# A change to a kernel

A Trainium2 kernel in raw Bass. Each change is traced through the code before it is run; then its result is given, and at the end why.

## The inputs

From the reference program:

~~~python
D_MODEL = 1024
BATCH = 1
SEQ = 1024
DEPTH = 1
MIX_WIDTH = D_MODEL // 2
HG_KEY_DIM = 128
HG_HEADS = MIX_WIDTH // HG_KEY_DIM
HG_VAL_DIM = MIX_WIDTH // HG_HEADS
HG_KEY_WIDTH = HG_HEADS * HG_KEY_DIM
HG_WIDTH = HG_HEADS * HG_VAL_DIM
HG_CHUNK = 64
DIFF_HEAD_DIM = 64
DIFF_HEADS = MIX_WIDTH // (2 * DIFF_HEAD_DIM)
DIFF_QK_WIDTH = DIFF_HEADS * 2 * DIFF_HEAD_DIM
DIFF_V_WIDTH = DIFF_HEADS * 2 * DIFF_HEAD_DIM
Q_BLOCK = 128
IN_WIDTH = 2 * HG_KEY_WIDTH + 2 * HG_WIDTH + 2 * DIFF_QK_WIDTH + 2 * DIFF_V_WIDTH + 2 * D_MODEL
RMS_EPS = 1e-6
kernel_name = "hybrid_hgrn2_diffattn_gated_block"
_drawn_inputs = setup_inputs
def setup_inputs(seed: int = 0) -> dict:
    key = jax.random.key(seed)
    ks = jax.random.split(key, 20)
    f32 = jnp.float32
    n = lambda k, shape, s: jax.random.normal(k, shape, f32) * s
    return {
        "x": n(ks[0], (BATCH, SEQ, D_MODEL), 1.0),
        "c": n(ks[1], (BATCH, D_MODEL), 1.0),
        "w_ada": n(ks[2], (DEPTH, D_MODEL, 3 * D_MODEL), D_MODEL ** -0.5),
        "b_ada": n(ks[3], (DEPTH, 3 * D_MODEL), 0.01),
        "g_pre": 1.0 + n(ks[4], (DEPTH, D_MODEL), 0.02),
        "g_post": 1.0 + n(ks[5], (DEPTH, D_MODEL), 0.02),
        "w_in": n(ks[6], (DEPTH, D_MODEL, IN_WIDTH), D_MODEL ** -0.5),
        "lb_logits": n(ks[7], (DEPTH + 1, HG_KEY_WIDTH), 0.5),
        "hg_norm_gain": 1.0 + n(ks[8], (DEPTH, HG_WIDTH), 0.02),
        "lambda_q1": n(ks[9], (DEPTH, DIFF_HEAD_DIM), 0.1),
        "lambda_k1": n(ks[10], (DEPTH, DIFF_HEAD_DIM), 0.1),
        "lambda_q2": n(ks[11], (DEPTH, DIFF_HEAD_DIM), 0.1),
        "lambda_k2": n(ks[12], (DEPTH, DIFF_HEAD_DIM), 0.1),
        "diff_norm_gain": 1.0 + n(ks[13], (DEPTH, DIFF_V_WIDTH), 0.02),
        "w_branch_a": n(ks[14], (DEPTH, HG_WIDTH, D_MODEL), HG_WIDTH ** -0.5),
        "w_branch_b": n(ks[15], (DEPTH, DIFF_V_WIDTH, D_MODEL), DIFF_V_WIDTH ** -0.5),
        "w_out": n(ks[16], (DEPTH, D_MODEL, D_MODEL), D_MODEL ** -0.5),
    }
def setup_inputs(seed=0):
    import zlib
    import numpy as np
    out = dict(_drawn_inputs(seed))
    spreads = {}
    factors = {'b_ada': 3.826,
     'g_pre': 3.243,
     'g_post': 13.595,
     'hg_norm_gain': 31.342,
     'lambda_q1': 27.691,
     'lambda_k1': 41.558,
     'lambda_k2': 37.352,
     'diff_norm_gain': 38.007,
     'lambda_q2': 8.0}
    for name, (base, spread) in spreads.items():
        noise = np.random.default_rng([zlib.crc32(name.encode()), seed]).standard_normal(out[name].shape)
        drawn = base * np.exp(spread * noise) if base else spread * noise
        out[name] = __import__('jax').numpy.asarray(drawn.astype(out[name].dtype))
    for name, factor in factors.items():
        out[name] = (out[name] * factor).astype(out[name].dtype)
    return out
~~~

## The kernel

This version passes the check below. Parts that the changes do not touch are left out, as marked.

~~~python
from contextlib import ExitStack
import numpy as np
import concourse.bass as bass
from concourse import mybir
ALU = mybir.AluOpType
ACT = mybir.ActivationFunctionType
AX_X = mybir.AxisListType.X
F32 = mybir.dt.float32
F32R = mybir.dt.float32r
I32 = mybir.dt.int32
P = 128
D = 1024
S = 1024
KT = D // P
NT = S // P
HALF = 512
HEADS = 4
MIX = 512
LEVELS = [1, 2, 4, 8, 16, 32, 64]
EPS = 1e-6
# ... lines 21 to 25 left out
RS = 2.0 ** -12
# ... lines 27 to 32 left out
GROUPS = 4 * (HEADS + 2)
PROD = 7
STEPS = GROUPS * PROD
ROUND = 4 * PROD
PAIRS_OUT = NT // 2
END = STEPS + PAIRS_OUT * PROD
M1, M2, M6, M5, M7, M3, M4 = range(PROD)
# ... lines 40 to 48 left out
def use(n):
    return n - 6
# ... lines 51 to 60 left out
def act_reads(n):
    return sum((m % PROD) in COPIED for m in range(n + 1))
def dve_reads(n):
    return sum((m % PROD) in ADDED for m in range(2 * PROD, n + 1))
# ... lines 65 to 119 left out
    return before(u, [k for k, e in BANK_Y.items() if e == "act"])
def y_dve(u):
    return before(u, [k for k, e in BANK_Y.items() if e == "dve"])
# ... lines 123 to 130 left out
def build(nc, x, c, w_ada, b_ada, g_pre, g_post, w_in, lb_logits, hg_norm_gain, lambda_q1, lambda_k1,
          lambda_q2, lambda_k2, diff_norm_gain, w_branch_a, w_branch_b, w_out, out):
    ctx = ExitStack()
    with ctx:
        BLOCK = 4096
        START = SCRATCH + 128
        def block_at(name, at, n=1, dt=F32, shape=None):
            return nc.alloc_sbuf_tensor_at(name, shape or [P, int(n * 1024)], dt, offset=START + int(at * BLOCK))
# ... lines 139 to 148 left out
        xq = [[block_at(f"xq{kh}{th}", 44 + 4 * kh + 2 * th, 2) for th in range(2)] for kh in range(2)]
# ... lines 150 to 187 left out
        wb_raw = [block_at(f"wb_raw{z}", 28 + z / 2, 0.5) for z in range(2)]
        wb_hi = [block_at(f"wb_hi{z}", 29 + z / 2, 0.5, F32R) for z in range(2)]
        wb_lo = [block_at(f"wb_lo{z}", 52 + z / 2, 0.5, F32R) for z in range(2)]
        wo_12 = block_at("wo_12", 24, 2)
        wo_22 = block_at("wo_22", 30, 2)
# ... lines 193 to 198 stand in the diff
        def small(name, n, dt=F32):
            t = nc.alloc_sbuf_tensor_at(name, [P, n], dt, offset=small_at[0])
            small_at[0] += 4 * ((n + 7) // 8 * 8)
            return t
        ident = small("ident", P)
# ... lines 204 to 208 left out
        def col(n):
            used[0] += n
            return cols[:, used[0] - n:used[0]]
        c_col, b_mod, b_gate = col(KT), col(2 * KT), col(KT)
        pre_col, post_col = col(KT), col(KT)
        gain_a, gain_b, lb_raw = col(HEADS), col(HEADS), col(2 * HEADS)
        VECS = used[0]
        vec_cols = cols[:, 0:VECS]
        c_sig, c_silu, gate_col = col(KT), col(KT), col(KT)
        mod_b, mod_1, mod_s = col(KT), col(KT), col(KT)
        mod_both = cols[:, used[0] - 3 * KT:used[0] - KT].rearrange("p (z e) -> p z e", z=2)
        b_both = b_mod.rearrange("p (z e) -> p z e", z=2)
        lb_diff, lb, one_less_lb = col(HEADS), col(HEADS), col(HEADS)
        ss_x, r_x = col(NT), col(NT)
# ... lines 223 to 229 stand in the diff
        sp = ctx.enter_context(nc.psum_tensor("sp", [P, 2, 1024], F32))
        bx = ctx.enter_context(nc.psum_tensor("bx", [P, HALF], F32))
        by = ctx.enter_context(nc.psum_tensor("by", [P, HALF], F32))
        def sem(name):
            return ctx.enter_context(nc.semaphore(name))
# ... lines 235 to 238 left out
        s_xl = [sem(f"s_xl{n}") for n in range(NT)]
# ... lines 240 to 263 left out
        s_wsum = sem("s_wsum")
        s_wlo = sem("s_wlo")
        s_first = sem("s_first")
        s_proj = sem("s_proj")
        s_pja = sem("s_pja")
        s_pjd = sem("s_pjd")
# ... lines 270 to 301 left out
        s_agd = sem("s_agd")
        s_gpr = sem("s_gpr")
        s_gps = sem("s_gps")
        s_gp = sem("s_gp")
        s_gb = sem("s_gb")
# ... lines 307 to 315 stand in the diff
        out_v = out[0]
        nc_ok = nc.allow_non_contiguous_dma(reason="columns of small vectors")
        ctx.enter_context(nc_ok)
        block = ctx.enter_context(nc.Block())
        mod_bank = sp[:, 1, HALF:2 * HALF]
        br_banks = [by, bx, sp[:, 1, 0:HALF], sp[:, 1, HALF:2 * HALF]]
        first_banks = [[by[:, :], bx[:, :]], [pj[0][:, :], pj[1][:, :]],
# ... lines 323 to 325 left out
        def part(t, n):
            return t[:, n * HALF:(n + 1) * HALF]
# ... lines 328 to 332 left out
        def y_tile(j, kh, t):
            v = y_all[:, :].rearrange("p (k n) -> p k n", k=KT)
            return v[:, 4 * kh:4 * kh + 4, (t + 4 * j) * P:(t + 4 * j + 1) * P]
        def in_four(t):
            return t.rearrange("p (k n) -> p k n", k=4)
# ... lines 338 to 346 left out
        def _(sp_):
            def load_w(g):
                for m in range(4):
                    j, kh = divmod(m, 2)
                    name, n = tile_of(g, j)
                    base = BASE[name] + P * n
                    sp_.dma_start(w_raw[g % 2][m][:, :].rearrange("p (k n) -> p k n", k=4),
                                  w_in_v[:, 4 * kh:4 * kh + 4, base:base + P]).then_inc(s_wq[g % 2][m], 16)
            def load_wb(m):
                b, mm = divmod(m, KT)
                if m >= 2:
                    sp_.wait_ge(s_wblo, m - 1)
                src = (w_branch_a if b == 0 else w_branch_b)[0].rearrange("(k p) n -> p k n", p=P)
                sp_.dma_start(wb_raw[m % 2][:, :].rearrange("p (k n) -> p k n", k=HEADS),
                              src[:, :, mm * P:(mm + 1) * P]).then_inc(s_wb[m % 2], 16)
            def load_half(g, kh):
                for j in range(2):
                    name, n = tile_of(g, j)
                    base = BASE[name] + P * n
                    sp_.dma_start(w_raw[g][2 * j + kh][:, :].rearrange("p (k n) -> p k n", k=4),
                                  w_in_v[:, 4 * kh:4 * kh + 4, base:base + P]).then_inc(s_wq[g][2 * j + kh], 16)
            w_mod = w_ada[0, :, 0:2 * D].rearrange("k (z f) -> k z f", z=2)
            for half in range(2):
                for t in range(4 * half, 4 * half + 4):
                    sp_.dma_start(x_in[:, t * D:(t + 1) * D], x_v[t * P:(t + 1) * P, :]).then_inc(s_xl[t], 16)
                load_half(half, 0)
            for p, (a, b) in enumerate(PIECES):
                for kk in range(KT):
                    if p == 2 and kk == 0:
                        sp_.wait_ge(s_acc, KT)
# ... lines 377 to 380 left out
            for n, t in enumerate((lambda_q1, lambda_k1, lambda_q2, lambda_k2)):
                sp_.dma_start(lam_in[:, n, :], t.to_broadcast([P, 64])).then_inc(s_lam, 16)
            for g in range(2, GROUPS):
                sp_.wait_ge(s_wlo, 6 if g == 2 else use(PROD * (g - 1)))
                load_w(g)
                if g == 3:
                    sp_.wait_ge(s_bl, 16)
                    sp_.wait_ge(s_t4, 1)
                    sp_.wait_ge(s_t3, 1)
                    for kk in range(KT):
                        if kk >= 4:
                            sp_.wait_ge(s_agd, kk - 3)
                        sp_.dma_start(ada_g[kk % 4][:, :],
                                      w_ada[0, kk * P:(kk + 1) * P, 2 * D:3 * D]).then_inc(s_agl[kk % 4], 16)
                r, pair = divmod(g, 4)
                if pair == 3 and 1 <= r <= HEADS:
                    sp_.wait_ge(s_oah, 2 * r)
                    sp_.dma_start(o_dram[0][r - 1], oa[:, :]).then_inc(s_kept[0], 16)
                if pair == 1 and 2 <= r <= HEADS + 1:
                    sp_.wait_ge(s_obh, 2 * (r - 1))
                    sp_.dma_start(o_dram[1][r - 2], ob[:, :]).then_inc(s_kept[1], 16)
            for b in range(2):
                sp_.wait_ge(s_kept[b], 16 * HEADS)
            sp_.wait_ge(s_wlo, use(PROD * (GROUPS - 1)))
            load_wb(0)
            load_wb(1)
            sp_.wait_ge(s_proj, use(STEPS - PROD + M1) + 1)
            for h in range(HEADS):
                sp_.dma_start(o_raw[0][h][:, :], o_dram[0][h]).then_inc(s_or[0], 16)
            sp_.wait_ge(s_proj, use(STEPS - PROD + M5) + 1)
            for h in range(HEADS):
                sp_.dma_start(o_raw[1][h][:, :], o_dram[1][h]).then_inc(s_or[1], 16)
            def load_wo(n, dst, kh, nh):
                src = w_out[0, kh * HALF:(kh + 1) * HALF, nh * HALF:(nh + 1) * HALF].rearrange("(k p) n -> p k n", p=P)
                sp_.dma_start(in_four(dst[:, :]), src).then_inc(s_wo[n], 16)
            def load_res(i):
                t, j = divmod(i, 2)
                sp_.dma_start(res[i % 4][:, :], x_v[(t + 4 * j) * P:(t + 4 * j + 1) * P, :]).then_inc(s_xr[i % 4], 16)
            sp_.wait_ge(s_olo[0], HEADS)
            load_wo(0, b_raw[M1], 0, 0)
            for m in range(2, 2 * KT):
                load_wb(m)
                if m == 2:
                    sp_.wait_ge(s_proj, use(STEPS - 1) + 1)
                    load_wo(1, wo_12, 0, 1)
                if m == 3:
                    sp_.wait_ge(s_wlo, use(STEPS - 1) + 1)
                    load_wo(2, wo_22, 1, 1)
                if m == 10:
                    sp_.wait_ge(s_unit["br"], 16)
                    load_wo(3, b_raw[M2], 1, 0)
            sp_.wait_ge(s_ysum, 2 * KT)
            for i in range(4):
                load_res(i)
            for i in range(NT - 1):
                t, j = divmod(i, 2)
                sp_.wait_ge(s_fin, i + 1)
                sp_.dma_start(out_v[(t + 4 * j) * P:(t + 4 * j + 1) * P, :], rows_o[t % 2][j][:, :]).then_inc(s_out[t % 2], 16)
                if i + 4 < NT:
                    load_res(i + 4)
# ... lines 441 to 447 stand in the diff
        N_IDENT = 10 + 1
        N_CONST = 10 + 2 + 6 + 6
        @block.gpsimd
        def _(pool):
            def select(view, pattern, base, mult, fill, op=ALU.is_ge):
                pool.affine_select(out=view, in_=view, compare_op=op, fill=fill, base=base,
                                   pattern=pattern, channel_multiplier=mult).then_inc(s_const, 1)
# ... lines 455 to 468 left out
            def combine(dst, a, b, op):
                if sums[0]:
                    pool.wait_ge(s_wsum, sums[0])
                pool.tensor_tensor(dst[:, :], a[:, :], b[:, :], op).then_inc(s_wsum, 1)
                sums[0] += 1
                pool.wait_ge(s_wsum, sums[0])
            def ring_free(v):
                if v >= 4:
                    pool.wait_ge(s_proj, ring_at(v))
            def high(v, raw):
                pool.tensor_copy(w_hi[slot(v)][:, :], raw[:, :]).then_inc(s_whi, 1)
            def low(v, g, raw):
# ... lines 481 to 484 left out
                pool.tensor_tensor(w_lo[slot(v)][:, :], raw[:, :], w_hi[slot(v)][:, :].bitcast(F32),
                                   ALU.subtract).then_inc(s_wlo, 1)
# ... lines 487 to 490 left out
            def first_sum(g):
                for e in (0, 2):
                    pool.wait_ge(s_wq[g % 2][e], 16 * (g // 2 + 1))
                combine(w_raw[g % 2][2], w_raw[g % 2][0], w_raw[g % 2][2], ALU.subtract)
            def weights(g, m):
                a11, a12, a21, a22 = w_raw[g % 2]
# ... lines 497 to 505 left out
                elif m == M6:
                    s2 = w_sum[slot(v)]
                    pool.wait_ge(s_wq[g % 2][3], 16 * (g // 2 + 1))
                    pool.wait_ge(s_wlo, v)
# ... lines 510 to 516 left out
                else:
                    if m == M3:
                        combine(a12, a12, a21, ALU.add)
                    ring_free(v)
                    split(v, g, {M5: a11, M7: a21, M3: a12, M4: a22}[m])
            for v in range(8):
                kh, j = divmod(v, 4)
                ring_free(v)
                pool.wait_ge(s_wq[j // 2][2 * (j % 2) + kh], 16)
                split(v, 0, w_raw[j // 2][2 * (j % 2) + kh])
            first_sum(2)
            for g in range(2, GROUPS):
                for m in range(PROD):
                    weights(g, m)
                if g + 1 < GROUPS:
                    first_sum(g + 1)
            def wb_low(m):
# ... lines 534 to 537 left out
                pool.tensor_tensor(wb_lo[z][:, :], wb_raw[z][:, :], wb_hi[z][:, :].bitcast(F32),
                                   ALU.subtract).then_inc(s_wblo, 1)
            for m in range(2 * KT):
                wb_low(m)
            def combine_y(dst, a, b, op):
                pool.wait_ge(s_wsum, sums[0])
                pool.tensor_tensor(dst, a, b, op).then_inc(s_wsum, 1)
                sums[0] += 1
                pool.wait_ge(s_wsum, sums[0])
            def low_y(v, raw):
                ring_free(v)
                pool.wait_ge(s_whj, act_highs(v) + 1)
                pool.tensor_tensor(in_four(w_lo[slot(v)][:, :]), raw, in_four(w_hi[slot(v)][:, :].bitcast(F32)),
                                   ALU.subtract).then_inc(s_wlo, 1)
            def first_sum_y(t):
                pool.wait_ge(s_ysum, KT)
                combine_y(y_tile(1, 0, t), y_tile(0, 0, t), y_tile(1, 0, t), ALU.subtract)
            s2 = in_four(y_sum[:, :])
            def second_sum_y(t):
                pool.wait_ge(s_ysum, 2 * KT)
                pool.wait_ge(s_unit["br"], 4 * KT)
                combine_y(s2, y_tile(1, 1, t), y_tile(1, 0, t), ALU.subtract)
            first_sum_y(0)
            for t in range(PAIRS_OUT):
                a11, a12, a21, a22 = [y_tile(j, kh, t) for j in range(2) for kh in range(2)]
                v = use(STEPS + PROD * t)
                low_y(v + M1, a11)
# ... lines 565 to 570 stand in the diff
                combine_y(a12, a12, a22, ALU.subtract)
                low_y(v + M5, a11)
                low_y(v + M7, a21)
# ... lines 574 to 586 stand in the diff
                name, h, n = u
                if name in BANK_X:
                    if x_act(u):
                        pe.wait_ge(s_xa, x_act(u))
                elif name in BANK_Y:
                    if y_act(u):
# ... lines 593 to 595 left out
                if name == "qk":
                    i = n
                    pe.wait_ge(s_pja, act_reads(at_product(h, 2, M4)))
                    pe.wait_ge(s_pjd, dve_reads(at_product(h, 3, M3)))
# ... lines 600 to 611 left out
                if name == "tr":
                    i, half = divmod(n, 2)
# ... lines 614 to 623 left out
                elif name in ("vt", "dvt"):
                    if name == "vt" and h == 0:
                        pe.wait_ge(s_pja, 5 + n)
                    else:
                        pe.wait_ge(s_pjd, dve_reads(at_product(h, 1 if name == "vt" else 2, M3 if n else M2)))
# ... lines 629 to 631 left out
                elif name == "lev":
                    if n == 0:
                        pe.wait_ge(s_f, 2 * h + 2)
                        pe.wait_ge(s_pja, act_reads(at_product(h, 0, M4)))
                        if h:
                            pe.wait_ge(s_pjd, dve_reads(at_product(h, 0, M7)))
# ... lines 638 to 661 left out
                elif name == "o":
                    pe.wait_ge(s_yd, y_dve(("st", h, 1)) + 1)
                    for cc in range(4 * n, 4 * n + 4):
                        cs = slice(cc * P, (cc + 1) * P)
                        dst = by[:, (cc % 4) * P:(cc % 4 + 1) * P]
# ... lines 667 to 831 left out
        def _(act):
# ... lines 833 to 855 left out
            def affine(e):
                kh, th, kk = e // 8, e // 4 % 2, e % 4
# ... lines 858 to 861 left out
            def block_high(e):
                kh, th, kk = e // 8, e // 4 % 2, e % 4
# ... lines 864 to 915 left out
            def event(n):
# ... lines 917 to 939 left out
                else:
                    name, e = tile_of(g, 1)
                    dst = home(g, 1, 0)
# ... lines 943 to 991 left out
            def weight_high(n):
                g, m = divmod(n, PROD)
                a11, a12, a21, a22 = w_raw[g % 2]
# ... lines 995 to 1007 left out
            def exps(h, i):
# ... lines 1009 to 1013 left out
                for m in range(2):
# ... lines 1015 to 1018 left out
                    dst = p0[i % 2] if m == 0 else p1
                    act.activation(dst[:, 0:w], sp[:, m, 0:w], ACT.Exp, bias=nm[:, 2 * (i % 2) + m:2 * (i % 2) + m + 1],
                                   scale=0.125, accum_out=den[:, 2 * (i % 2) + m:2 * (i % 2) + m + 1]).then_inc(s_exp, 1)
            def unit(u):
# ... lines 1023 to 1051 left out
                elif name == "ssa":
                    act.wait_ge(s_unit["ssa"], 2 * h + n + 1)
                    act.activation(part(rms, n), by[:, :], ACT.Copy, scale=UP * RS / P, bias=EPS * RS).then_inc(s_ya, 1)
                elif name == "ssb":
# ... lines 1056 to 1058 left out
                    act.activation(sig[:, :], bx[:, :], ACT.Copy, scale=UP * RS / P, bias=EPS * RS).then_inc(s_xa, 1)
            def o_high(b):
                act.wait_ge(s_or[b], 16 * HEADS)
                act.wait_ge(s_proj, use(STEPS - PROD + (M2 if b == 0 else M7)) + 1)
# ... lines 1063 to 1074 left out
            for m in range(2 * PROD, SLOTS + 2):
# ... lines 1076 to 1088 left out
                for h, e in recurrence(m, GATEA_AT, GATEA_0):
                    if h == 0:
                        act.wait_ge(s_pja, 8)
                        gate_sig(gate_a, 1 - e)
                    elif e == 0:
                        act.wait_ge(s_pjd, dve_reads(at_product(h, 1, M7)))
                        gate_sig(gate_a, 1)
                    else:
                        act.wait_ge(s_pja, act_reads(at_product(h, 1, M4)))
                        gate_sig(gate_a, 0)
                for h, e in attention(m, GATEB_AT):
                    if h and e == 0:
                        act.wait_ge(s_obh, 2 * h)
                    if e == 0:
                        act.wait_ge(s_pjd, dve_reads(at_product(h, 3, M7)))
                        gate_sig(gate_b, 1)
                    else:
                        act.wait_ge(s_pja, act_reads(at_product(h, 3, M4)))
# ... lines 1107 to 1109 left out
                g, x = divmod(n, PROD)
                if z == 1 and x == 0 and g > 4 * (HEADS + 1):
                    for p, j, half in ((M2, 0, 0), (M7, 1, 1), (M3, 0, 1)):
                        merge_gate(g - 1, p, j, half)
                if z == 1 and x in (1, 2, 3, 4) and 4 * (HEADS + 1) <= g < GROUPS:
                    merge_gate(g - 4, *((M2, 0, 0), (M4, 1, 0), (M7, 1, 1), (M3, 0, 1))[x - 1])
# ... lines 1116 to 1127 left out
                if m in SUM_HIGH_AT:
                    e = SUM_HIGH_AT[m]
                    if e == M6:
                        act.wait_ge(s_t2, 4)
                    elif e == M5:
                        act.wait_ge(s_t1, 4)
                    elif e == M7:
# ... lines 1135 to 1141 left out
                if m == 2 * (STEPS - PROD + M2 + 3):
                    o_high(0)
                if m == 2 * (STEPS - PROD + M7 + 2):
                    o_high(1)
                if m in (SLOTS - 10, SLOTS - 8):
                    wb_high((m - SLOTS + 10) // 2)
            def y_high(n):
                g, m = divmod(n, PROD)
                t = g - GROUPS
                v = use(n)
                a11, a12, a21, a22 = [y_tile(j, kh, t) for j in range(2) for kh in range(2)]
# ... lines 1153 to 1160 stand in the diff
                if n % 2 == 0 and 2 <= n < 4 * KT - 2:
                    wb_high(n // 2 + 1)
                if n == 6:
                    act.wait_ge(s_olo[0], HEADS)
                    act.wait_ge(s_wo[0], 16)
                    sum_high(M1, b_raw[M1])
                if n == 10:
                    act.wait_ge(s_olo[1], HEADS)
                    act.wait_ge(s_t1, 5)
                    sum_high(M5, b_raw[M5])
                if n == 18:
                    act.wait_ge(s_t2, 5)
                    act.wait_ge(s_unit["br"], 16)
                    sum_high(M6, b_raw[M4])
                    act.wait_ge(s_gb, 1)
                    act.activation(gp_row[:, 0:HALF], pj[0][:, :], ACT.Copy)
                    act.activation(gp_row[:, HALF:D], pj[1][:, :], ACT.Copy).then_inc(s_gpr, 1)
                if n == 20:
                    act.wait_ge(s_wo[3], 16)
                    sum_high(M2, b_raw[M2])
                if n == 24:
# ... lines 1182 to 1190 stand in the diff
                act.activation(r_o[:, i:i + 1], r_o[:, i:i + 1], ACT.Sqrt, scale=RS_HALF * RS_HALF).then_inc(s_rsqo, 1)
            y_high(STEPS + M2)
            act.wait_ge(s_unit["br"], 4 * KT)
            sum_high(M3, wo_22)
            for n in range(STEPS, END):
                t, x = divmod(n - STEPS, PROD)
                if n > STEPS:
                    event(n - 1)
                if n + 2 < END:
                    y_high(n + 2)
                if t == 0 and x == 1:
                    act.wait_ge(s_t3, 2)
                    sum_high(M7, b_raw[M7])
                if t == 0 and x == 2:
                    sum_high(M4, b_raw[M4])
                if t and x == 0:
# ... lines 1207 to 1220 stand in the diff
        @block.vector
        def _(dve):
            seq = [0]
            def then(ins):
                seq[0] += 1
                ins.then_inc(s_dv, 1)
                dve.wait_ge(s_dv, seq[0])
# ... lines 1228 to 1230 left out
            dve.tensor_tensor(lb_diff, lb_raw[:, 0:HEADS], lb_raw[:, HEADS:2 * HEADS], ALU.subtract).then_inc(s_lb, 1)
            dve.wait_ge(s_sigc, 1)
            then(dve.tensor_tensor(c_silu, c_col, c_sig, ALU.mult))
            dve.tensor_scalar(gain_a, gain_a, RS_HALF, None, ALU.mult)
            dve.tensor_scalar(gain_b, gain_b, (1.0 - LAM_INIT) * RS_HALF, None, ALU.mult).then_inc(s_gain, 1)
            def norm(half):
                dve.wait_ge(s_ssx, 4 * half + 4)
                ts = slice(4 * half, 4 * half + 4)
                then(dve.tensor_scalar(ss_x[:, ts], ss_x[:, ts], RS / D, EPS * RS, ALU.mult, ALU.add))
                dve.reciprocal(r_x[:, ts], ss_x[:, ts]).then_inc(s_rx, 1)
            def scale_x(t):
                x_t = x_in[:, t * D:(t + 1) * D]
                dve.tensor_scalar(x_t, x_t, r_x[:, t:t + 1], None, ALU.mult).then_inc(s_xna, 1)
            def add_ada(p, kk):
# ... lines 1245 to 1248 left out
                if kk == 0:
                    dve.tensor_scalar(part_acc, ada[p][kk][:, :], c_silu[:, 0:1], None, ALU.mult).then_inc(s_acc, 1)
                else:
                    dve.wait_ge(s_acc, KT * p + kk)
                    dve.scalar_tensor_tensor(out=part_acc, in0=ada[p][kk][:, :], scalar=c_silu[:, kk:kk + 1], in1=part_acc,
                                             op0=ALU.mult, op1=ALU.add).then_inc(s_acc, 1)
            def mod_piece(p):
# ... lines 1256 to 1258 left out
                then(dve.tensor_tensor(mod_both[:, :, a:b], psum[:, :, a:b], b_both[:, :, a:b], ALU.add))
                dve.scalar_tensor_tensor(out=mod_s[:, a:b], in0=mod_1[:, a:b], scalar=1.0, in1=pre_col[:, a:b], op0=ALU.add,
                                         op1=ALU.mult).then_inc(s_mod, 1)
            LO_OF = ((M1, M7), (M2, M3))
            def block_low(e):
                kh, th, kk = e // 8, e // 4 % 2, e % 4
                m = LO_OF[kh][th]
                dve.wait_ge(s_bh, e + 1)
                dve.tensor_tensor(part(b_lo[m], kk), part(xq[kh][th], kk), part(b_hi[m], kk).bitcast(F32),
                                  ALU.subtract).then_inc(s_bl, 1)
# ... lines 1269 to 1301 left out
            for kk in range(4):
                dve.tensor_tensor(part(b_raw[M5], kk), part(xq[0][1], kk), part(xq[0][0], kk), ALU.subtract).then_inc(s_t1, 1)
# ... lines 1304 to 1307 left out
            for kk in range(4):
                dve.tensor_tensor(part(b_raw[M6], kk), part(xq[1][1], kk), part(b_raw[M5], kk), ALU.subtract).then_inc(s_t2, 1)
            dve.wait_ge(s_t2, 4)
            dve.tensor_tensor(b_raw[M4][:, :], xq[1][0][:, :], b_raw[M6][:, :], ALU.subtract).then_inc(s_t4, 1)
            dve.wait_ge(s_proj, 4)
            dve.tensor_tensor(b_raw[M7][:, :], xq[1][1][:, :], xq[0][1][:, :], ALU.subtract).then_inc(s_t3, 1)
            def sum_low(m, raw):
                dve.wait_ge(s_bhi[m], 1)
                dve.tensor_tensor(b_lo[m][:, :], raw[:, :], b_hi[m][:, :].bitcast(F32), ALU.subtract).then_inc(s_blo[m], 1)
# ... lines 1317 to 1319 left out
            def event(n):
# ... lines 1321 to 1326 left out
                if g >= GROUPS:
# ... lines 1328 to 1331 left out
                    dve.wait_ge(s_proj, use(n) + 1)
                    dve.wait_ge(s_pja, act_reads({M2: n - 1, M7: n - 1, M3: n - 3}[m]))
# ... lines 1334 to 1379 left out
            def unit(u):
# ... lines 1381 to 1389 left out
                elif name == "lev":
                    dve.wait_ge(s_unit["lev"], 8 * h + n + 1)
                    if n == 0:
                        if h:
                            dve.wait_ge(s_unit["o"], 2 * h)
                        for z in range(2):
                            zp = slice(64 * z, 64 * z + 64)
                            dst = sc[zp, :].rearrange("p (c t) -> p c t", c=NT)[:, :, 64 * z:64 * z + 64]
                            src = by[zp, :].rearrange("p (c t) -> p c t", c=NT)
                            eye = ident[zp, 64 * z:64 * z + 64].rearrange("p (a t) -> p a t", a=1)
                            ins = dve.tensor_tensor(dst, src, eye.to_broadcast([64, NT, 64]), ALU.mult)
                        ins.then_inc(s_yd, 1)
                        dve.tensor_tensor(q[:, :], q[:, :], f[:, :], ALU.mult).then_inc(s_upd, 1)
                    else:
# ... lines 1404 to 1409 left out
                        if g == 64:
                            dst = sc[0:64, :].rearrange("p (c s j) -> p c s j", c=NT, s=2)[:, :, 1, :]
                            ins = dve.tensor_copy(dst, by[0:64, :].rearrange("p (c j) -> p c j", c=NT))
                        else:
                            for z in range(2):
                                zp = slice(64 * z, 64 * z + 64)
                                dst = sc[zp, :].rearrange("p (c y b s j) -> p c y b s j", c=NT, y=2, s=2, j=g)[:, :, z, :, 1, :]
                                mask = masks[n - 1][zp, 32 * z:32 * z + 32].bitcast(I32).rearrange("p (a b j) -> p a b j", a=1, j=g)
                                src = by[zp, 0:NT * 32].rearrange("p (c b j) -> p c b j", c=NT, j=g)
# ... lines 1419 to 1422 left out
                elif name == "st":
# ... lines 1424 to 1428 left out
                    for cc in range(4 * n, min(4 * n + 4, NT - 1)):
                        dst, src = st[:, cc * P:(cc + 1) * P], by[:, (cc % 4) * P:(cc % 4 + 1) * P]
                        if cc == 0:
                            ins = dve.tensor_copy(dst, src)
                        else:
                            ins = dve.scalar_tensor_tensor(out=dst, in0=st[:, (cc - 1) * P:cc * P], scalar=f128_[:, cc:cc + 1],
# ... lines 1435 to 1452 left out
            def combine(h, i):
# ... lines 1454 to 1457 left out
                dve.scalar_tensor_tensor(out=p0[i % 2][:, 0:w], in0=p0[i % 2][:, 0:w], scalar=rden[:, 0:1], in1=p1[:, 0:w],
                                         op0=ALU.mult, op1=ALU.add).then_inc(s_comb, 1)
            def finish(o, root, gain, gate, done):
                then(dve.tensor_tensor(o, o, root, ALU.mult))
                dve.scalar_tensor_tensor(out=o, in0=o, scalar=gain, in1=gate, op0=ALU.mult, op1=ALU.mult).then_inc(done, 1)
            def o_low(b):
                for h in range(HEADS):
                    dve.wait_ge(s_ohi[b], h + 1)
                    if h == 0:
                        dve.wait_ge(s_proj, use(STEPS - PROD + (M6 if b == 0 else M3)) + 1)
                    cut = slice(h * S, (h + 1) * S)
                    dve.tensor_tensor(o_lo[b][:, cut], o_raw[b][h][:, :], o_hi[b][:, cut].bitcast(F32),
                                      ALU.subtract).then_inc(s_olo[b], 1)
            for m in range(2 * PROD, SLOTS + 2):
# ... lines 1472 to 1500 left out
                if m in range(30, 54, 3):
                    kk = (m - 30) // 3
                    dve.wait_ge(s_agl[kk % 4], 16 * (kk // 4 + 1))
                    if kk == 0:
                        dve.tensor_scalar(acc_g[:, :], ada_g[0][:, :], c_silu[:, 0:1], None, ALU.mult).then_inc(s_agd, 1)
                    else:
                        dve.wait_ge(s_agd, kk)
                        dve.scalar_tensor_tensor(out=acc_g[:, :], in0=ada_g[kk % 4][:, :], scalar=c_silu[:, kk:kk + 1],
                                                 in1=acc_g[:, :], op0=ALU.mult, op1=ALU.add).then_inc(s_agd, 1)
# ... lines 1510 to 1521 left out
                if m == 54:
                    dve.wait_ge(s_gps, 1)
                    then(dve.tensor_tensor(gate_col, bx[:, 0:KT], b_gate, ALU.add))
                    dve.tensor_tensor(gate_col, gate_col, post_col, ALU.mult).then_inc(s_gp, 1)
                if m == 2 * (STEPS - PROD + M6 + 3):
                    o_low(0)
            o_low(1)
            def combine_w(m, a, b, done):
                dve.tensor_tensor(b_raw[m][:, :], a[:, :], b[:, :], ALU.subtract).then_inc(done, 1)
            def low_w(m, raw, done):
                dve.wait_ge(s_bhi[m], done)
                dve.tensor_tensor(b_lo[m][:, :], raw[:, :], b_hi[m][:, :].bitcast(F32), ALU.subtract).then_inc(s_blo[m], 1)
            for n in range(4 * KT):
                b, mh = divmod(n, 2 * KT)
                m, half = divmod(mh, 2)
                if n == 0:
                    dve.wait_ge(s_ms, 25)
                elif n == 2 * KT:
                    dve.wait_ge(s_ms, 28)
                    dve.wait_ge(s_pja, act_reads(STEPS - 1))
                dve.wait_ge(s_unit["br"], n + 1)
                bank = br_banks[n % 4]
                if b == 0:
                    dve.tensor_tensor(part(y[m], half), bank[:, :], part(y[m], half), ALU.mult).then_inc(s_bro, 1)
                else:
                    dve.tensor_tensor(part(sb[m], half), bank[:, :], part(sb[m], half), ALU.mult).then_inc(s_bro, 1)
                    dve.wait_ge(s_bro, n + 1)
                    dve.tensor_tensor(part(sb[m], half), part(y[m], half), part(sb[m], half), ALU.add).then_inc(s_ysum, 1)
                if n == 6:
# ... lines 1551 to 1553 left out
                    combine_w(M5, wo_12, b_raw[M1], s_t1)
                if n == 8:
                    dve.wait_ge(s_t1, 5)
                    dve.wait_ge(s_wo[2], 16)
                    dve.wait_ge(s_proj, use(STEPS - 1) + 1)
                    combine_w(M4, wo_22, b_raw[M5], s_t2)
# ... lines 1560 to 1562 left out
                if n == 12:
                    low_w(M5, b_raw[M5], 2)
                if n == 18:
                    low_w(M6, b_raw[M4], 2)
                if n == 20:
                    dve.wait_ge(s_wo[3], 16)
                    dve.wait_ge(s_blo[M6], 2)
                    combine_w(M4, b_raw[M2], b_raw[M4], s_t4)
                if n == 22:
# ... lines 1572 to 1600 stand in the diff
                if t == 0 and x == 2:
                    dve.wait_ge(s_t3, 2)
# ... lines 1603 to 1619 stand in the diff
    import concourse.bacc as bacc
    from concourse.bass_utils import run_bass_kernel_spmd
    nc = bacc.Bacc("TRN2", target_bir_lowering=False, num_devices=1, dynamic_dma_scratch_size=SCRATCH)
    arrays, args = {}, []
    for name in _INS:
        a = np.ascontiguousarray(inputs[name])
# ... lines 1626 to 1631 left out
~~~

## The check

Each version is built for the chip and then run in the instruction-level simulator with its race detector on. The run must end, and the outputs must be finite and agree with the reference within bounds. A version can fail by a data race, a semaphore race, a deadlock, NaN or inf, wrong values, a read of memory that it has not written, or a refusal by the build. The simulator fills memory that was never written with NaN and refuses most reads of bytes that still belong to an earlier tile. The race detector takes semaphore waits and drains, with what follows from them, as order. Queue order serves between TensorE's matmuls and transposes, except in the row-tile case below; on another engine it does not order a compute instruction's write after an earlier compute instruction's read, whatever the distance. It also counts as data races, when nothing orders them, two engines on one PSUM bank and 32-partition quadrant, reads included; two matmuls from different row tiles of one tiling mode into one bank and quadrant; and two Pool instructions in which different Q7 cores both read or both write the same 16 partitions, the cores being counted from each operand's start partition. A wait on an engine's compute instruction covers its earlier compute instructions. Most reads of SBUF or PSUM bytes last written under another tensor's name are refused, padding included.

## Change 1, to the kernel above

~~~diff
--- before.py
+++ after.py
@@ -193,6 +193,7 @@
         y_sum = block_at("y_sum", 29, 0.5)
         gp_row = block_at("gp_row", 53)
         sq_o = block_at("sq_o", 28)
+        scaled = [block_at(f"scaled{j}", (52, 30)[j]) for j in range(2)]
         rows_o = [[block_at(f"rows_o{z}{j}", 36 + 2 * z + j) for j in range(2)] for z in range(2)]
         res = [block_at(f"res{n}", 40 + n) for n in range(4)]
         small_at = [START + 54 * BLOCK + 2048]
@@ -223,7 +224,7 @@
         f64_, f128_ = col(16), col(8)
         lam_sum, lam_exp, neg_lam = col(2), col(2), col(1)
         mx, nm, den, rden, c1 = col(2), col(4), col(4), col(2), col(1)
-        ss_o, r_o, t_o = col(NT), col(NT), col(1)
+        ss_o, r_o, t_o, part_o = col(NT), col(NT), col(1), col(1)
         assert used[0] <= 256
         o_dram = [nc.dram_tensor(f"o_kept{b}", [HEADS, P, S], F32).ap() for b in "ab"]
         pj = [ctx.enter_context(nc.psum_tensor(f"pj{n}", [P, HALF], F32)) for n in range(2)]
@@ -307,9 +308,10 @@
         s_y2s = sem("s_y2s")
         s_ro = sem("s_ro")
         s_rsqo = sem("s_rsqo")
-        s_y2f = sem("s_y2f")
         s_xr = [sem(f"s_xr{n}") for n in range(4)]
-        s_fin, s_finp = sem("s_fin"), sem("s_finp")
+        s_fin = sem("s_fin")
+        s_gps_o = sem("s_gps_o")
+        s_dsum = sem("s_dsum")
         s_out = [sem(f"s_out{n}") for n in range(2)]
         w_in_v = w_in[0].rearrange("(k p) n -> p k n", p=P)
         x_v = x[0]
@@ -441,7 +443,7 @@
             last = rows_o[1][1]
             sp_.wait_ge(s_fin, NT)
             sp_.dma_start(out_v[(NT - 1) * P:NT * P, HALF:D], part(last, 1)).then_inc(s_out[1], 16)
-            sp_.wait_ge(s_finp, 1)
+            sp_.wait_ge(s_fin, NT + 1)
             sp_.dma_start(out_v[(NT - 1) * P:NT * P, 0:HALF], part(last, 0)).then_inc(s_out[1], 16)
             sp_.wait_ge(s_out[0], 16 * NT // 2)
             sp_.wait_ge(s_out[1], 16 * NT // 2 + 16)
@@ -565,6 +567,8 @@
                 low_y(v + M2, a12)
                 if t == 0:
                     second_sum_y(0)
+                else:
+                    pool.wait_ge(s_dsum, 2 * t)
                 pool.wait_ge(s_wlo, v + M6)
                 combine_y(a11, s2, a11, ALU.add)
                 low_y(v + M6, s2)
@@ -574,13 +578,6 @@
                 combine_y(a12, a12, a21, ALU.add)
                 low_y(v + M3, a12)
                 low_y(v + M4, a22)
-                if t + 1 < PAIRS_OUT:
-                    first_sum_y(t + 1)
-                    second_sum_y(t + 1)
-            pool.wait_ge(s_y2f, NT)
-            pool.wait_ge(s_xr[3], 32)
-            last = rows_o[1][1]
-            pool.tensor_tensor(part(last, 0), part(last, 0), part(res[3], 0), ALU.add).then_inc(s_finp, 1)
         @block.tensor
         def _(pe):
             def unit(u):
@@ -1153,8 +1150,12 @@
                 act.wait_ge(s_proj, ring_at(v))
                 if m in (M1, M2, M4):
                     act.wait_ge(s_ysum, {M1: KT - 1, M2: 2 * KT - 1, M4: 2 * KT}[m])
+                elif t == 0:
+                    act.wait_ge(s_wsum, 5 * (GROUPS - 2) + {M6: 2, M5: 3, M7: 1, M3: 5}[m])
+                elif m in (M6, M7):
+                    act.wait_ge(s_dsum, 2 * t if m == M6 else 2 * t - 1)
                 else:
-                    act.wait_ge(s_wsum, 5 * (g - 2) + {M6: 2, M5: 3, M7: 1, M3: 5}[m])
+                    act.wait_ge(s_wsum, 5 * (GROUPS - 1) + 3 * (t - 1) + (1 if m == M5 else 3))
                 raw = {M1: a11, M2: a12, M6: in_four(y_sum[:, :]), M5: a11, M7: a21, M3: a12, M4: a22}[m]
                 act.activation(in_four(w_hi[slot(v)][:, :]), raw, ACT.Copy).then_inc(s_whj, 1)
             for n in range(4 * KT):
@@ -1182,9 +1183,9 @@
                     act.activation(t_o, ones[:, 0:1], ACT.Sqrt)
                 if n == 28:
                     y_high(STEPS + M1)
-            def square_o(i, src, dst):
-                if i:
-                    act.wait_ge(s_y2s, i)
+            def square_o(k, src, dst):
+                if k:
+                    act.wait_ge(s_y2s, k)
                 act.activation(sq_o[:, 0:src.shape[-1]], src, ACT.Square, accum_out=dst).then_inc(s_y2s, 1)
             def root_o(i):
                 act.wait_ge(s_ro, i + 1)
@@ -1207,14 +1208,16 @@
                     i = 2 * t - 1
                     act.wait_ge(s_pja, act_reads(n - 1))
                     square_o(i, rows_o[(t - 1) % 2][1][:, :], ss_o[:, i:i + 1])
-                if t and x == 1:
+                if t and x == 2:
                     root_o(2 * t - 1)
+                if t == PAIRS_OUT - 1 and x == PROD - 2:
+                    act.wait_ge(s_pjd, dve_reads(n - 1))
+                    square_o(NT - 2, part(rows_o[1][1], 1), ss_o[:, NT - 1:NT])
                 if x == PROD - 1:
                     i = 2 * t
                     act.wait_ge(s_pjd, dve_reads(n - 1))
-                    square_o(i, rows_o[t % 2][0][:, :], ss_o[:, i:i + 1])
+                    square_o(i if i < NT - 2 else NT - 1, rows_o[t % 2][0][:, :], ss_o[:, i:i + 1])
                     root_o(i)
-            square_o(NT - 1, part(rows_o[1][1], 1), ss_o[:, NT - 1:NT])
             act.wait_ge(s_proj, use(END - 1) + 1)
             square_o(NT, pj[(END - 1) % 2][:, :], t_o)
             root_o(NT - 1)
@@ -1572,29 +1575,31 @@
                     dve.wait_ge(s_t4, 2)
                     low_w(M2, b_raw[M2], 1)
             def norm_o(i):
-                t, j = divmod(i, 2)
-                if i == NT - 1:
-                    dve.wait_ge(s_y2s, NT + 1)
-                    then(dve.tensor_tensor(ss_o[:, i:i + 1], ss_o[:, i:i + 1], t_o, ALU.add))
-                else:
-                    dve.wait_ge(s_y2s, i + 1)
+                dve.wait_ge(s_y2s, i + 1 if i < NT - 2 else NT)
                 then(dve.tensor_scalar(ss_o[:, i:i + 1], ss_o[:, i:i + 1], RS / D, EPS * RS, ALU.mult, ALU.add))
                 dve.reciprocal(r_o[:, i:i + 1], ss_o[:, i:i + 1]).then_inc(s_ro, 1)
-                dve.wait_ge(s_rsqo, i + 1)
+            def scale_o(i):
+                t, j = divmod(i, 2)
                 if i == 0:
                     dve.wait_ge(s_gpr, 1)
+                dve.tensor_tensor(scaled[j][:, :], rows_o[t % 2][j][:, :], gp_row[:, :], ALU.mult).then_inc(s_gps_o, 1)
             def finish_o(i):
                 t, j = divmod(i, 2)
-                o = rows_o[t % 2][j][:, :]
-                norm_o(i)
-                dve.scalar_tensor_tensor(out=o, in0=o, scalar=r_o[:, i:i + 1], in1=gp_row[:, :],
-                                         op0=ALU.mult, op1=ALU.mult).then_inc(s_y2f, 1)
-                dve.wait_ge(s_y2f, i + 1)
+                dve.wait_ge(s_rsqo, i + 1)
+                dve.wait_ge(s_gps_o, i + 1 if i < NT - 2 else NT)
                 dve.wait_ge(s_xr[i % 4], 16 * (i // 4 + 1))
-                dve.tensor_tensor(o, o, res[i % 4][:, :], ALU.add).then_inc(s_fin, 1)
+                dve.scalar_tensor_tensor(out=rows_o[t % 2][j][:, :], in0=scaled[j][:, :], scalar=r_o[:, i:i + 1],
+                                         in1=res[i % 4][:, :], op0=ALU.mult, op1=ALU.add).then_inc(s_fin, 1)
+            def sums_y(t):
+                a11, a12, a21, a22 = [y_tile(j, kh, t) for j in range(2) for kh in range(2)]
+                dve.tensor_tensor(a21, a11, a21, ALU.subtract).then_inc(s_dsum, 1)
+                dve.wait_ge(s_dsum, 2 * t - 1)
+                dve.wait_ge(s_wlo, use(STEPS + PROD * (t - 1) + M6) + 1)
+                dve.tensor_tensor(in_four(y_sum[:, :]), a22, a21, ALU.subtract).then_inc(s_dsum, 1)
             dve.wait_ge(s_unit["br"], 4 * KT)
             combine_w(M7, wo_22, wo_12, s_t3)
             low_w(M3, wo_22, 1)
+            last = rows_o[1][1]
             for n in range(STEPS + 1, END):
                 t, x = divmod(n - STEPS, PROD)
                 event(n - 1)
@@ -1603,17 +1608,37 @@
                     low_w(M7, b_raw[M7], 2)
                     low_w(M4, b_raw[M4], 2)
                 if t and x == 1:
+                    dve.wait_ge(s_pja, act_reads(STEPS + PROD * (t - 1) + M4))
+                    scale_o(2 * t - 1)
+                if t and x == 2:
+                    norm_o(2 * t - 1)
                     finish_o(2 * t - 1)
+                if x == 4 and t + 1 < PAIRS_OUT:
+                    sums_y(t + 1)
+                if t == PAIRS_OUT - 1 and x == PROD - 2:
+                    dve.wait_ge(s_pjd, dve_reads(n - 1))
+                    dve.tensor_tensor(part(scaled[1], 1), part(last, 1), part(gp_row, 1), ALU.mult).then_inc(s_gps_o, 1)
                 if x == PROD - 1:
-                    finish_o(2 * t)
-            norm_o(NT - 1)
-            last = rows_o[1][1]
-            for n, src in enumerate((pj[(END - 1) % 2][:, :], part(last, 1))):
-                dve.scalar_tensor_tensor(out=part(last, n), in0=src, scalar=r_o[:, NT - 1:NT], in1=part(gp_row, n),
-                                         op0=ALU.mult, op1=ALU.mult).then_inc(s_y2f, 1)
-            dve.wait_ge(s_y2f, NT + 1)
+                    dve.wait_ge(s_pjd, dve_reads(n - 1))
+                    scale_o(2 * t)
+                    if t == PAIRS_OUT - 1:
+                        dve.wait_ge(s_y2s, NT - 1)
+                        then(dve.tensor_scalar(part_o, ss_o[:, NT - 1:NT], RS / D, EPS * RS, ALU.mult, ALU.add))
+                    norm_o(2 * t)
+                    if t < PAIRS_OUT - 1:
+                        finish_o(2 * t)
+            dve.wait_ge(s_proj, use(END - 1) + 1)
+            dve.tensor_tensor(part(scaled[1], 0), pj[(END - 1) % 2][:, :], part(gp_row, 0), ALU.mult).then_inc(s_gps_o, 1)
+            dve.wait_ge(s_y2s, NT + 1)
+            then(dve.scalar_tensor_tensor(out=ss_o[:, NT - 1:NT], in0=t_o, scalar=RS / D, in1=part_o, op0=ALU.mult, op1=ALU.add))
+            dve.reciprocal(r_o[:, NT - 1:NT], ss_o[:, NT - 1:NT]).then_inc(s_ro, 1)
+            finish_o(NT - 2)
+            dve.wait_ge(s_rsqo, NT)
+            dve.wait_ge(s_gps_o, NT + 1)
             dve.wait_ge(s_xr[3], 32)
-            dve.tensor_tensor(part(last, 1), part(last, 1), part(res[3], 1), ALU.add).then_inc(s_fin, 1)
+            for half in (1, 0):
+                dve.scalar_tensor_tensor(out=part(last, half), in0=part(scaled[1], half), scalar=r_o[:, NT - 1:NT],
+                                         in1=part(res[3], half), op0=ALU.mult, op1=ALU.add).then_inc(s_fin, 1)
 _INS = ["x", "c", "w_ada", "b_ada", "g_pre", "g_post", "w_in", "lb_logits", "hg_norm_gain", "lambda_q1", "lambda_k1",
         "lambda_q2", "lambda_k2", "diff_norm_gain", "w_branch_a", "w_branch_b", "w_out"]
 def kernel(**inputs):
~~~

### Trace

1. The hunks in order.
 - Memory: `scaled0` at block 52, `scaled1` at block 30, 4096 bytes each, plus one more column `part_o`.
 - Semaphores: `s_y2f` and `s_finp` go, `s_gps_o` and `s_dsum` come.
 - SP: the last store waits `s_fin` NT+1.
 - Pool: waits `s_dsum` 2t for t>0. The y sums for t≥1 and the last residual add are removed.
 - ACT `y_high`: new thresholds on `s_wsum` and `s_dsum`.
 - ACT squares: keyed by order k. `root_o(2t-1)` moves to x=2, and the half-row square moves to t=3, x=5.
 - DVE: `norm_o`, `scale_o`, `finish_o`, `sums_y`, and a new tail that reads `pj` early.

2. Columns. The sum is 32+16+16 for the vectors, 24+24+12+16 up to `r_x`, then 24+5+13, then 8+8+1+1. That makes 200, and `assert used[0] <= 256` holds. One semaphore pair replaces another, so the count is unchanged.

3. Does `scaled0` hit live `wb_lo`? It covers both `wb_lo` buffers at 52 and 52.5. The DVE's `dve.wait_ge(s_unit["br"], 4 * KT)` precedes every `scale_o`, and the branch matmuls are the readers of those buffers. `scaled1` covers the first half of `wo_22` (30 to 32). Its readers are ACT's `sum_high(M3, wo_22)`, closed by `low_w` waiting `s_bhi`, and the DVE's own `combine_w` and `low_w(M3)`. The `then` inside `norm_o(0)` at t=0, x=6 waits on a later DVE instruction before `scale_o(1)` at t=1, x=1. Each half of `scaled` is written under its own name before it is read. The allocations of lines 139 to 148 and 150 to 187 are left out.

4. `s_wsum` by hand. Weight groups 2 to 23 make 5*22 = 110 combines. For t=0, first sum gives 111 (M7), second 112 (M6), a11 113 (M5), and the two a12 sums 115 (M3), matching `{M6: 2, M5: 3, M7: 1, M3: 5}`. For t=1 Pool makes three: 116 (M5) and 118 (M3). The formula gives 5*23+0+1 = 116 and 118. For t=3 it gives 122 and 124, which also agree.

5. `sums_y(1)` at t=0, x=4: a21 = a11 - a21 brings `s_dsum` to 1, the DVE waits 1, then waits `s_wlo` for t=0's M6 low part, and writes `y_sum` (2). Is an ACT read of the old `y_sum` still open? Pool's `low_y` waits `s_whj` for that high part, so both readers have finished. Pool's t=1 waits `s_dsum` 2 before it changes a11, so the DVE's read of a11 is over. ACT's M7 needs 1 and its M6 needs 2. The operands and signs equal those of `first_sum_y` and `second_sum_y`. For t=3 the values are 5 and 6, and no `sums_y(4)` runs.

6. Could that wait lock up? At DVE (t, x=4) it needs Pool's low of M6 in group t. ACT issues that high part two products ahead, on `s_dsum` 2t from the previous group (on `s_wsum` when t=0). No wait points forward to the DVE's x=4, so no cycle appears.

7. Squares: k runs 0 (0,6), 1 (1,0), 2 (1,6), 3 (2,0), 4 (2,6), 5 (3,0), 6 for the half row (3,5), 7 for row 6 (3,6), and 8 for `t_o`. The DVE's `part_o` waits 7, which covers `ss_o[7]`. `norm_o(6)` waits 8, and the tail waits 9 for `t_o`. The value is t_o*RS/D + (ss*RS/D + EPS*RS), as before.

8. Is half 1 of the last row final at x=5? `merge_gate` pairs M7 with (1, 1), so half 1 of j=1 is final after M7. `dve_reads(n - 1)` with n-1 at M7 is awaited on both ACT and DVE. The event bodies themselves are left out.

9. `s_gps_o` counts: rows 0 to 5 give 1 to 6, the half row 7, row 6 gives 8, and half 0 gives 9. `finish_o(6)` waits 8 and the tail waits 9. Overwriting `scaled[1]` half 1 at (3,5) after `finish_o(5)` read it at (3,2) is covered by the `s_pjd` wait on the later M7 event. `scaled[0]` is rewritten only behind the `s_pjd` wait at x=6.

10. `finish_o` writes `rows_o` where ACT's square read it. `s_rsqo` i+1 comes from ACT after that square. `s_fin` goes 1 to 7 for rows 0 to 6, 8 for half 1 and 9 for half 0, and SP stores in that order. `root_o(2t-1)` at ACT x=2 waits `norm_o(2t-1)` at DVE x=2, whose square came at ACT x=0. That closes too.

11. The tail reads PSUM. ACT: `act.wait_ge(s_proj, use(END - 1) + 1)`, then `square_o(NT, pj[(END - 1) % 2][:, :], t_o)`, which also waits `s_y2s` 8. DVE: `dve.wait_ge(s_proj, use(END - 1) + 1)`, then the new `dve.tensor_tensor(part(scaled[1], 0), pj[(END - 1) % 2][:, :], ...)`. END is 168+28 = 196, so both read `pj[1]` on all 128 partitions. Does anything order them?

12. DVE after ACT: the old text put the `pj` read behind `norm_o(NT-1)`, which waited `s_y2s` NT+1, raised by that very square. Now `dve.wait_ge(s_y2s, NT + 1)` stands after the `pj` read. The last `s_y2s` value awaited before the read is 8, in `norm_o(6)`, which is the previous square.

13. ACT after DVE: the last DVE signal that ACT takes before the square is `s_ro` 7 in `root_o(6)`, raised by `norm_o(6)` before the DVE's `pj` read. ACT waits nowhere on `s_gps_o`. `s_proj` only releases both engines. The two reads are therefore unordered on every schedule. The Trainium skill's PSUM page states that ScalarE and VectorE reads of one bank and quadrant collide, reads against reads included, and that colliding readers mostly return wrong data. The check counts the pair as a data race.

14. Weighing: the counts, the aliases and the moved y sums all close. The one fault found is the unordered pair of reads of bank `pj[1]` by ACT and DVE at the end. It does not depend on left-out lines, since the printed tail shows every wait between them. The run should otherwise end with right values in the simulator, so the detector is expected to report the bank conflict first.

Verdict before the run: it fails with a data race (chance of passing: 4 in 100).

### Result

The version failed with a data race.

~~~text
PsumBankConflict: PSUM bank conflict (core 0): Activation READ(pj1) and the earlier DVE READ(pj1) both use PSUM bank 1, partitions 0-31, and nothing orders them: the earlier instruction is DVE instruction #702 and engine Activation is only synchronized with DVE instructions through #701.
Prior Instruction I-10195 : DVE TensorTensor wait:S[s_proj]>=190 out=[dt.float32@scaled1_184_set:[[1024, 128], [1, 512]]] in=[dt.float32@pj1_set:[[512, 128], [1, 512]], dt.float32@gp_row_181_set:[[1024, 128], [1, 512]]] op=AluOpType.mult  update:S[s_gps_o]++1
Current Instruction I-8596 : ACT Activation wait:S[s_y2s]>=8 out=[dt.float32@sq_o_182_set:[[1024, 128], [1, 512]], dt.float32@cols_196_set+198:[[256, 128], [1, 1]]] in=[dt.float32@pj1_set:[[512, 128], [1, 512]], 0, 1, 0] func=ActivationFunctionType.Square  update:S[s_y2s]++1
~~~

## Trying a fix

Steps 11 to 13 found it: DVE TensorTensor #702, which waits only `s_proj` 190, and the ACT Square waiting `s_y2s` 8 both read `pj1`; ACT knows DVE through #701. The DVE read must follow the Square, by an earlier `s_y2s` 9 wait that the tail already needs.

~~~diff
--- before.py
+++ after.py
@@ -1629,6 +1629,6 @@
                         finish_o(2 * t)
             dve.wait_ge(s_proj, use(END - 1) + 1)
+            dve.wait_ge(s_y2s, NT + 1)
             dve.tensor_tensor(part(scaled[1], 0), pj[(END - 1) % 2][:, :], part(gp_row, 0), ALU.mult).then_inc(s_gps_o, 1)
-            dve.wait_ge(s_y2s, NT + 1)
             then(dve.scalar_tensor_tensor(out=ss_o[:, NT - 1:NT], in0=t_o, scalar=RS / D, in1=part_o, op0=ALU.mult, op1=ALU.add))
             dve.reciprocal(r_o[:, NT - 1:NT], ss_o[:, NT - 1:NT]).then_inc(s_ro, 1)
~~~

The Square raises `s_y2s` to 9 on completion, so the DVE read of `pj1` now follows it. ACT reaches that Square after `s_ro` 7, raised by `norm_o(6)` before the moved wait, so no cycle forms. All counts and values stay. The remaining risk is a later fault in the tail: its overwrites of `scaled1` and `last` appear covered by `s_pjd`, `s_gps_o` and `s_rsqo`, though left-out event lines carry part of that. Chance of passing: 90 in 100.

The patched version passed the check.

The pass confirms that the moved wait orders the two reads of `pj1` and that no second fault stood behind the first in the simulator; the patched version was not run on a chip. The patch cures the fault. It gives up the overlap of the DVE multiply with the last Square. The multiply could also stand after the last `s_ro` increment, since `finish_o(NT - 2)` needs only the eighth `s_gps_o`.

## Why change 1 failed

The rule that decides the case stands in the check's own text: two engines on one PSUM bank and quadrant count as a data race when nothing orders them, reads included; the Trainium skill's PSUM page adds that ScalarE and VectorE accesses there at the same time collide, reads against reads included. Before the change, the DVE tail began with `norm_o(NT-1)`, whose wait for the last Square stood ahead of its own `pj` read. By that page a chip is exposed too, with `PSUM_COLLISION`, status 1004 and mostly wrong data for colliding readers. Not run on a chip.

The trace in hindsight. The forecast before the run was right, by the real cause. Steps 11 to 13 decided it, and they hold.

The message also shows `t_o` at column 198, which agrees with the total of 200 in step 2. The patched version's pass settles, for the simulator, the doubts on block aliases, `s_dsum`, `s_wsum` and the last half row, since it keeps those lines. Step 8 leaned on `merge_gate` pairs while the event bodies are left out, and step 9 on where the unseen `event` raises `s_pjd`.

To carry over. When an instruction that accesses PSUM is moved ahead of a wait, check whether that wait also kept it apart from another engine's access to the same bank and quadrant, because two unordered accesses there conflict even when both are reads.
